# A change to a kernel

A Trainium2 kernel in raw Bass. Each change is traced through the code before it is run; then its result is given, and at the end why.

## The inputs

From the reference program:

~~~python
D_MODEL = 2048
BATCH = 1
SEQ = 512
DEPTH = 2
HEAD_DIM = 128
N_MIX_HEADS = 8
GDN_QK_HEADS = 4
MIX_WIDTH = N_MIX_HEADS * HEAD_DIM
GDN_QK_WIDTH = GDN_QK_HEADS * HEAD_DIM
N_MEM = 256
MEM_HEADS = 4
MEM_WIDTH = MEM_HEADS * HEAD_DIM
CONV_WIDTH = 4
GDN_CHUNK = 64
SB_BLOCK = 128
SB_SUB = 32
PEER_HEADS = 4
PEER_NKEYS = 128
PEER_EXPERTS = PEER_NKEYS * PEER_NKEYS
PEER_QDIM = 256
PEER_HALF = PEER_QDIM // 2
PEER_HALF_TOPK = 16
PEER_TOPK = 8
PEER_BLOCK = 128
N_MIXERS = 2
N_GDN_LAYERS = (DEPTH + 1) // 2
N_SB_LAYERS = DEPTH // 2
DN_ALPHA = (2.0 * DEPTH) ** 0.25
DN_BETA = (8.0 * DEPTH) ** -0.25
LN_EPS = 1e-5
RMS_EPS = 1e-6
GDN_CONV_CH = 2 * GDN_QK_WIDTH + MIX_WIDTH
GDN_IN = 2 * GDN_QK_WIDTH + 2 * MIX_WIDTH + 2 * N_MIX_HEADS + MEM_WIDTH
SB_IN = 3 * MIX_WIDTH + MEM_WIDTH
kernel_name = 'hybrid_gdn_stickbreak_peer_deepnorm'
~~~

The reference program's inputs, by name, type and shape:

~~~text
x: float32 [1, 512, 2048]
mem: float32 [1, 256, 2048]
gdn_w_in: float32 [1, 2048, 3600]
gdn_conv: float32 [1, 4, 2048]
gdn_a_log: float32 [1, 8]
gdn_dt_bias: float32 [1, 8]
gdn_onorm: float32 [1, 128]
sb_w_in: float32 [1, 2048, 3584]
mem_w_kv: float32 [2, 2048, 1024]
w_out: float32 [2, 1536, 2048]
ln_mix_g: float32 [2, 2048]
ln_mix_b: float32 [2, 2048]
peer_w_q: float32 [2, 2048, 1024]
peer_keys: float32 [2, 2, 128, 128]
peer_u: float32 [2, 16384, 2048]
peer_v: float32 [2, 16384, 2048]
ln_ffn_g: float32 [2, 2048]
ln_ffn_b: float32 [2, 2048]
~~~

## The kernel

This version passes the check below. Parts that the changes do not touch are left out, as marked.

~~~python
from contextlib import ExitStack
import concourse.bass as bass
from concourse import mybir
F32 = mybir.dt.float32
U32 = mybir.dt.uint32
ALU = mybir.AluOpType
ACT = mybir.ActivationFunctionType
AX_X = mybir.AxisListType.X
P = 128
CHUNK = 64
SUB = 4
WCOLS = 256
RING = 3
DIAGS = 3
GROUP = 8
HALF_TOPK = 16
TOPK = 8
# ... lines 18 to 21 left out
def build(nc, x, mem, gdn_w_in, gdn_conv, gdn_a_log, gdn_dt_bias, gdn_onorm, sb_w_in, mem_w_kv, w_out,
          ln_mix_g, ln_mix_b, peer_w_q, peer_keys, peer_u, peer_v, ln_ffn_g, ln_ffn_b, out):
    _, S, D = x.shape
# ... lines 25 to 28 left out
    TU = 2
# ... lines 30 to 34 left out
    PH = peer_w_q.shape[2] // (2 * P)
    NK = peer_keys.shape[2]
    NE = peer_u.shape[1]
    SLOTS = PH * TOPK
    KO = w_out.shape[1] // P
    ALPHA = (2.0 * DEPTH) ** 0.25
    SCALE = float(P) ** -0.5
    assert (S, D, DEPTH, NMEM, T, H, MH, PH, NK) == (512, 2048, 2, 256, 256, 8, 4, 4, 128)
    UNITS = [(l, f) for l in range(DEPTH) for f in range(HALVES)]
    NPROJ = 14
    NOUT = D // WCOLS
# ... lines 46 to 54 stand in the diff
    def plan_norm(kind, u):
        for c in range(4):
            plan("norm_g", kind, u, c)
# ... lines 58 to 63 stand in the diff
            load("mem", l, user=("memT", l, 7))
            for j in range(8):
# ... lines 66 to 121 stand in the diff
        def sb(name, shape, dt=F32):
            return ctx.enter_context(nc.sbuf_tensor(name, shape, dt))
        def sem(name):
            return ctx.enter_context(nc.semaphore(name))
        acc = ctx.enter_context(nc.psum_tensor("acc", [P, 4, 512], F32))
# ... lines 127 to 129 left out
        W = sb("W", [P, 2, KT * WCOLS])
# ... lines 131 to 207 left out
        gate = sb("gate", [P, 2, TU, SLOTS])
        idx = sb("idx", [P, 2, TU, SLOTS], U32)
        hdot = sb("hdot", [P, 2, GROUP])
        gel = sb("gel", [P, 2, GROUP])
        coef = sb("coef", [P, 2, GROUP])
# ... lines 213 to 269 left out
        def norm_index(kind, u):
            if kind == 0:
                return u if u < HALVES else 2 * u - HALVES + 1
            return 2 * u + HALVES if u < HALVES else 2 * HALVES * (DEPTH - 1) + u
        def bank(*name):
            return banks[:, PLAN[name] % BANKS, :]
# ... lines 276 to 279 left out
        def _(sp):
# ... lines 281 to 291 left out
            def weights(*name):
                m = LOADS[name]
                if m >= 2:
                    full(sp, *USER[m - 2])
# ... lines 296 to 300 left out
                else:
                    if what == "kv":
                        src = mem_w_kv[a, :, WCOLS * name[2]:WCOLS * (name[2] + 1)]
                    elif what == "proj":
# ... lines 305 to 319 left out
            for name in LOADS:
# ... lines 321 to 329 left out
        def _(pool):
# ... lines 331 to 357 left out
            def gather(ring, rows, landed, used, u, k):
                n = u * TU * SLOTS + k
                if n >= RING:
                    pool.wait_ge(used, n - RING + 1)
                t, s = k // SLOTS, k % SLOTS
                pool.indirect_dma_start(ring[:, n % RING, :], None, rows,
# ... lines 364 to 373 stand in the diff
                                    link(pool.memset(sbmask[:, :, :], 1.0))
                                    pool.affine_select(out=sbmask[:, :, :], in_=sbmask[:, :, :], compare_op=ALU.is_gt, fill=0.0,
                                                       base=0, pattern=[[-P, 2], [1, T]], channel_multiplier=-1
                                                       ).then_inc(sbmask_made, 1)
# ... lines 378 to 384 stand in the diff
            order = [0]
            def group(*name):
# ... lines 387 to 392 stand in the diff
            def done(ins):
                ins.then_inc(group_done, 1)
            def weights(*name):
                m = LOADS[name]
                pe.wait_ge(w_landed[m % 2], 16 * (m // 2 + 1))
# ... lines 398 to 410 left out
            def norm(kind, u):
                l = UNITS[u][0]
                for c in range(4):
                    for v, name in enumerate(("norm_g", "norm_b")):
                        ps = group(name, kind, u, c)
                        for i in range(2):
                            r = 8 * (4 * kind + 2 * v + l) + 2 * c + i
# ... lines 418 to 420 left out
            def x_transposes(u, which):
# ... lines 422 to 433 left out
                was_read(pe, "xT", u, which, 5)
                was_read(pe, "xT", u, which, 4)
                was_read(pe, "xT", u, which, 7)
                was_read(pe, "xT", u, which, 6)
            def project(u):
                l = UNITS[u][0]
                for w in range(NPROJ):
                    ps = group("proj", u, w)
                    tokens = l % 2 == 1 and 8 <= w < 12
                    (by_token if tokens else by_feature)(ps, weights("proj", u, w), xT, KT)
            def memory_kv(l):
                m = LOADS[("mem", l)]
                pe.wait_ge(w_landed[m % 2], 16 * (m // 2 + 1))
                rows = W[:, m % 2, :].rearrange("p (t d) -> p t d", t=2)
                for j in range(8):
                    ps = sub(group("memT", l, j))
                    for i in range(SUB):
                        last = pe.transpose(ps[:, i, :], rows[:, j // 4, ((j % 4) * SUB + i) * P:((j % 4) * SUB + i + 1) * P],
                                            ident[:, :])
                    done(last)
                for j in range(4, 8):
                    was_read(pe, "memT", l, j)
                for w in range(NKV):
                    ps = group("kv", l, w)
                    (by_feature if w < NKV // 2 else by_token)(ps, weights("kv", l, w), xT, KT)
            def deltanet(u):
                f = UNITS[u][1]
                ps = group("ba", u)
# ... lines 462 to 467 left out
                ps = group("gcum", u)
# ... lines 469 to 474 left out
                ps = group("rows", u)
# ... lines 476 to 478 left out
                for i in range(4):
                    pe.wait_ge(squared, 4 * f + i + 1)
                    done(pe.matmul(group("l2", u, i), ones[:, :], sq[i % 2], start=True, stop=True))
                for j in range(HQ):
                    delta_heads(u, j)
            def delta_heads(u, j):
                f = UNITS[u][1]
                gj = HQ * f + j
                if j == 0:
                    pe.wait_ge(qk_normed, 4 * f + 4)
                    was_read(pe, "rows", u)
                ps = sub(group("ktok", u, j))
# ... lines 491 to 493 left out
                ps = sub(group("vtok", u, j))
# ... lines 495 to 497 left out
                for s, base in (("bcb", 0), ("bcg", H)):
# ... lines 499 to 505 left out
                ps = sub(group("seg", u, j))
# ... lines 507 to 509 left out
                ps = sub(group("kq", u, j))
# ... lines 511 to 514 left out
                was_read(pe, "bcb", u, j)
                ps = sub(group("kk", u, j))
# ... lines 517 to 525 left out
                was_read(pe, "T0", u, j)
                for n in range(len(LEVELS)):
# ... lines 528 to 534 left out
                    was_read(pe, "P", u, j, n)
                    ps = sub(group("TP", u, j, n))
# ... lines 537 to 539 left out
                    ps = sub(group("PU", u, j, n))
# ... lines 541 to 543 left out
                was_read(pe, "PU", u, j, len(LEVELS) - 1)
# ... lines 545 to 553 left out
                was_read(pe, "u", u, j)
                was_read(pe, "w", u, j)
                was_read(pe, "bcg", u, j)
# ... lines 557 to 584 left out
                done(pe.matmul(group("oss", u, j), ones[:, :], Pm, start=True, stop=True))
            def scratch_banks(u, j):
                n = PLAN[("o", u, j)]
# ... lines 588 to 590 left out
            def stick_breaking(u):
                f = UNITS[u][1]
                nb = f + 1
                for h in range(H):
                    for b in range(nb):
                        ps = sub(group("z", u, h, b), 2)
                        if h == 0 and b == 0:
                            for w in range(10, 14):
                                was_read(pe, "proj", u, w)
# ... lines 600 to 604 left out
                    for b in range(nb):
                        ps = sub(group("later", u, h, b), 2)
# ... lines 607 to 612 left out
                    ps = group("sbo", u, h)
# ... lines 614 to 616 left out
            def memory_attention(u):
                for m in range(MH):
                    ps = sub(group("ms", u, m), 2)
# ... lines 620 to 623 left out
                    ps = sub(group("mpT", u, m))
# ... lines 625 to 628 left out
                    was_read(pe, "mpT", u, m)
                    ps = group("mo", u, m)
# ... lines 631 to 633 left out
            def out_projection(u):
                for w in range(NOUT):
                    ps = group("out", u, w)
                    if w == 0:
                        was_read(pe, "mo", u, MH - 1)
# ... lines 639 to 641 left out
                        else:
                            was_read(pe, "sbo", u, H - 1)
                    by_token(ps, weights("out", u, w), mixT, KO)
            def queries(u):
                for w in range(NQRY):
                    by_feature(group("qry", u, w), weights("qry", u, w), xT, KT)
                for t in range(TU):
                    for i in range(2):
                        ps = sub(group("score", u, t, i))
                        if t == 0 and i == 0:
                            for w in range(NQRY):
                                was_read(pe, "qry", u, w)
# ... lines 654 to 658 left out
            def expert_slot(u, k):
                n = u * TU * SLOTS + k
                pe.wait_ge(diag_made, n + 1)
                pe.wait_ge(v_landed[n % RING], 16 * (n // RING + 1))
                if k % SLOTS == 0 and n:
                    pe.wait_ge(acc_read, n // SLOTS)
                for c in range(4):
# ... lines 666 to 671 stand in the diff
            for i in range(2 * DEPTH):
                last = pe.transpose(ps[:, i, :], UR[:, 0, i * P:i * P + P], ident[:, :])
            done(last)
            def mix(u):
                l, f = UNITS[u]
# ... lines 677 to 683 left out
                memory_attention(u)
                out_projection(u)
                norm(0, u)
                x_transposes(u, 1)
# ... lines 688 to 700 stand in the diff
                ins.then_inc(s, 1)
                act.wait_ge(s, counts[s.name])
# ... lines 703 to 709 stand in the diff
                read(act.activation(dst, src, func, scale=scale), *name)
            def x_copies(u, which):
                if which == 0 and u:
                    act.wait_ge(routed, TU * u)
# ... lines 714 to 716 left out
            def memory_kv(l, u):
# ... lines 718 to 722 left out
                for w in range(NKV):
                    if w < NKV // 2:
                        copy_out(KM[:, 2 * w:2 * w + 2, :], "kv", l, w, shape=2)
                    else:
                        c = WCOLS * (w - NKV // 2)
                        copy_out(VM[:, :, c:c + WCOLS], "kv", l, w, shape=2)
            def project(u):
                l, f = UNITS[u]
                if l % 2 == 1:
                    for w in range(NPROJ):
                        if w < 4:
                            copy_out(qT[:, 2 * w:2 * w + 2, :], "proj", u, w, scale=SCALE, shape=2)
                        elif w < 8:
                            copy_out(sbkT[:, 2 * w - 8:2 * w - 6, f * T:f * T + T], "proj", u, w, shape=2)
                        elif w < 12:
                            c = WCOLS * (w - 8)
                            copy_out(sbv[:, TU * f:TU * f + TU, c:c + WCOLS], "proj", u, w, shape=2)
                        else:
                            copy_out(qmT[:, 2 * w - 24:2 * w - 22, :], "proj", u, w, shape=2)
# ... lines 742 to 746 left out
                for w in range(NPROJ):
                    if w < 8:
                        if w >= 2:
                            act.wait_ge(conv_made, 8 * f + w - 1)
                        copy_out(convin[:, w % 2, :, 3:3 + T], "proj", u, w, shape=2)
                        if w:
                            silu(w - 1)
                    elif w < 12:
                        if w == 8:
                            silu(7)
                        copy_out(zT[:, 2 * w - 16:2 * w - 14, :], "proj", u, w, func=ACT.Silu, shape=2)
                    else:
                        copy_out(qmT[:, 2 * w - 24:2 * w - 22, :], "proj", u, w, shape=2)
            def power(dst, src, scale):
                link(act.activation(dst, src, ACT.Ln, scale=scale, bias=eps[:, 1:2]))
                return act.activation(dst, dst, ACT.Exp, scale=-0.5)
            def deltanet(u):
                f = UNITS[u][1]
# ... lines 765 to 779 stand in the diff
                inverse(u, 3)
                for j in range(HQ):
# ... lines 782 to 793 stand in the diff
                gj = HQ * f + j
                if gj:
                    act.wait_ge(o_gated, 2 * gj)
                for i in range(SUB):
# ... lines 798 to 821 stand in the diff
                nb = f + 1
                for h in range(H):
                    if h:
                        act.wait_ge(att_made, H * f + h)
                    for b in range(nb):
                        copy_out(sb_z[:, 2 * b:2 * b + 2, :], "z", u, h, b, shape=2)
                    act.wait_ge(softplus_in, H * f + h + 1)
                    e = sb_e[:, 0:2 * nb, :]
# ... lines 830 to 846 stand in the diff
                        if t == 0:
# ... lines 848 to 854 stand in the diff
                act.wait_ge(stats_made, norm_index(kind, u) + 1)
                link(act.activation(rstd[:, :, 0], mv[:, :, 1], ACT.Ln, bias=eps[:, 0:1]))
                act.activation(rstd[:, :, 1], rstd[:, :, 0], ACT.Exp, scale=-0.5).then_inc(rstd_made, 1)
            def queries(u):
                for w in range(NQRY):
                    copy_out(qryT[:, 2 * w:2 * w + 2, :], "qry", u, w, shape=2)
                for t in range(TU):
                    if t:
                        act.wait_ge(routed, TU * u + t)
                    for i in range(2):
                        copy_out(s_sb[:, SUB * i:SUB * i + SUB, :], "score", u, t, i, shape=SUB)
                    act.wait_ge(cdiff_made, TU * u + t + 1)
                    act.activation(cd[:, :, :], cd[:, :, :], ACT.Exp).then_inc(cexp_made, 1)
            def expert_gelu(u, kk):
                n = u * TU * SLOTS // GROUP + kk
                act.wait_ge(dot_made, GROUP * (n + 1))
                if n >= 2:
                    act.wait_ge(coef_made, n - 1)
                act.activation(gel[:, n % 2, :], hdot[:, n % 2, :], ACT.Gelu).then_inc(gelu_made, 1)
            def expert_diag(u, k):
                n = u * TU * SLOTS + k
                if k % GROUP == 0:
                    act.wait_ge(coef_made, n // GROUP + 1)
                if n >= DIAGS:
# ... lines 879 to 884 stand in the diff
            link(act.activation(nexp[:, :], nexp[:, :], ACT.Exp))
            def mix(u):
                l, f = UNITS[u]
                if u >= HALVES:
# ... lines 889 to 893 left out
                (deltanet if l % 2 == 0 else stick_breaking)(u)
                memory_attention(u)
                norm(0, u)
                x_copies(u, 1)
# ... lines 898 to 914 stand in the diff
                ins.then_inc(s, 1)
# ... lines 916 to 922 stand in the diff
                    return
                for w in range(8):
                    r = w % 2
                    if w >= 2:
                        dve.wait_ge(qkv_made, 8 * f + w - 1)
                    if f == 0:
# ... lines 929 to 935 stand in the diff
                            c, o = convw[:, 2 * w + b, i:i + 1], convout[:, r, b, :]
                            src = convin[:, r, b, i:i + T]
                            if i == 0:
                                ins = dve.tensor_scalar(o, src, c, None, ALU.mult)
                            else:
                                ins = dve.scalar_tensor_tensor(out=o, in0=src, scalar=c, in1=o, op0=ALU.mult, op1=ALU.add)
                            if i == 3 and b == 1:
                                link(ins, conv_made)
                            elif b == 1:
# ... lines 945 to 951 stand in the diff
                link(dve.scalar_tensor_tensor(out=gx[:, :, 0:H], in0=ga[:, :, :], scalar=-1.0, in1=ga[:, :, :],
                                              op0=ALU.mult, op1=ALU.min), gate_in)
                dve.wait_ge(gate_exp, u + 1)
                link(dve.scalar_tensor_tensor(out=gl[:, :, :], in0=ga[:, :, :], scalar=0.0, in1=gl[:, :, :],
                                              op0=ALU.max, op1=ALU.add))
                link(dve.tensor_scalar(bg[:, :, 0:H], ge[:, :, H:2 * H], 1.0, None, ALU.add))
# ... lines 958 to 964 stand in the diff
                    dve.wait_ge(inverse_norm, (4 + HQ) * f + i + 1)
                    a = R[:, 512 * i:512 * i + 512]
                    link(dve.scalar_tensor_tensor(out=a, in0=a, scalar=SCALE if i < 2 else 1.0, in1=rs[i % 2],
                                                  op0=ALU.mult, op1=ALU.mult), qk_normed)
                for j in range(HQ):
                    delta_heads(u, j)
# ... lines 971 to 977 stand in the diff
                    dve.tensor_scalar(sub(Kp)[:, i, :], ps[:, t, :], bexpg[:, t, h:h + 1], None, ALU.mult).then_inc(kv_scaled, 1) \
                        if i == 3 else dve.tensor_scalar(sub(Kp)[:, i, :], ps[:, t, :], bexpg[:, t, h:h + 1], None, ALU.mult)
                for i in range(SUB):
# ... lines 981 to 1010 stand in the diff
                    if not last:
                        link(dve.tensor_copy(mv[:, 0, 0:1], eps[:, 0:1]), inverse_made)
                        link(dve.tensor_copy(mv[:, 0, 0:1], eps[:, 0:1]), inverse_made)
# ... lines 1014 to 1020 stand in the diff
                    n = 4 * gj + c
                    dve.wait_ge(ws_done, n + 1)
# ... lines 1023 to 1029 stand in the diff
                        s = state[:, 2 * j + h, :]
                        x0 = 16 + H * (c % 2) + 2 * j + h
                        ins = dve.scalar_tensor_tensor(out=s, in0=s, scalar=eg[:, t, x0:x0 + 1], in1=scr[1][:, P * h:P * h + P],
# ... lines 1033 to 1039 stand in the diff
            def stick_breaking(u):
                f = UNITS[u][1]
                nb = f + 1
# ... lines 1043 to 1049 stand in the diff
                    link(dve.scalar_tensor_tensor(out=XT[:, 2048:2048 + 512 * nb], in0=XT[:, 0:512 * nb], scalar=0.0,
                                                  in1=XT[:, 1024:1024 + 512 * nb], op0=ALU.max, op1=ALU.add))
# ... lines 1052 to 1058 stand in the diff
                    m = sb_att[:, 2 * nb - 2:2 * nb, :]
# ... lines 1060 to 1069 stand in the diff
                    link(ins, mprob_made)
# ... lines 1071 to 1077 stand in the diff
            def norm(kind, u):
                t0 = TU * UNITS[u][1]
                for t in range(TU):
                    for c in range(4):
                        ins = dve.bn_stats(stats[:, t, c, :], X[:, t0 + t, 512 * c:512 * c + 512])
# ... lines 1083 to 1086 left out
                dve.wait_ge(rstd_made, norm_index(kind, u) + 1)
                for t in range(TU):
                    a = X[:, t0 + t, :]
                    ins = dve.tensor_scalar(a, a, mv[:, t, 0:1], rstd[:, t, 1:2], ALU.subtract, ALU.mult)
                link(ins)
# ... lines 1092 to 1106 stand in the diff
                    link(ins)
                    for b in G8:
                        dve.max_index(ti[:, b, 0:8], tv[:, b, 0:8], s_sb[:, b, :])
                        ins = dve.match_replace(s_wk[:, b, :], tv[:, b, 0:8], s_sb[:, b, :], -3.0e38)
                    link(ins)
# ... lines 1112 to 1134 left out
                    h3 = [P, SLOTS, HALF_TOPK]
# ... lines 1136 to 1153 left out
            def expert_dot(u, k):
                n = u * TU * SLOTS + k
                dve.wait_ge(u_landed[n % RING], 16 * (n // RING + 1))
                if k % GROUP == 0 and n // GROUP >= 2:
                    dve.wait_ge(gelu_made, n // GROUP - 1)
                a = UR[:, n % RING, :]
                gi = (n // GROUP) % 2
                dve.tensor_tensor_reduce(a, a, X[:, TU * UNITS[u][1] + k // SLOTS, :], 1.0, 0.0, ALU.mult, ALU.add,
                                         hdot[:, gi, k % GROUP:k % GROUP + 1]).then_inc(dot_made, 1)
            def expert_coef(u, kk):
                n = u * TU * SLOTS // GROUP + kk
                dve.wait_ge(gelu_made, n + 1)
                if n >= 2:
                    dve.wait_ge(diag_made, GROUP * (n - 1))
                t, s = kk * GROUP // SLOTS, kk * GROUP % SLOTS
                dve.tensor_tensor(coef[:, n % 2, :], gel[:, n % 2, :], gate[:, u % 2, t, s:s + GROUP], ALU.mult).then_inc(coef_made, 1)
            def expert_sum(u, t):
                n = TU * u + t
                dve.wait_ge(v_used, SLOTS * (n + 1))
                dve.wait_ge(dot_made, SLOTS * (n + 1))
                a = X[:, TU * UNITS[u][1] + t, :]
                dve.scalar_tensor_tensor(out=a, in0=a, scalar=ALPHA, in1=acc[:, :, :].rearrange("p c n -> p (c n)"),
                                         op0=ALU.mult, op1=ALU.add).then_inc(acc_read, 1)
                dve.wait_ge(acc_read, n + 1)
# ... lines 1178 to 1180 left out
            def mix(u):
                l, f = UNITS[u]
                if u >= HALVES:
                    norm(1, u - HALVES)
                project(u)
                (deltanet if l % 2 == 0 else stick_breaking)(u)
                memory_attention(u)
# ... lines 1188 to 1206 stand in the diff
def kernel(**inputs):
    import numpy as _np
    import concourse.bacc as _bacc
    from concourse import mybir as _mybir
    from concourse.bass_utils import run_bass_kernel_spmd as _run
    nc = _bacc.Bacc("TRN2", target_bir_lowering=False, num_devices=1)
    arrays, args = {}, []
    for name in _INS:
        a = _np.ascontiguousarray(inputs[name])
        arrays[f"in_{name}"] = a
        args.append(nc.dram_tensor(f"in_{name}", a.shape, _mybir.dt.from_np(a.dtype), kind="ExternalInput").ap())
    shape = inputs['x'].shape
    args.append(nc.dram_tensor("out_0", shape, _mybir.dt.float32, kind="ExternalOutput").ap())
# ... lines 1220 to 1222 left out
~~~

## The check

Each version is built for the chip and then run in the instruction-level simulator with its race detector on. The run must end, and the outputs must be finite and agree with the reference within bounds. A version can fail by a data race, a semaphore race, a deadlock, NaN or inf, wrong values, a read of memory that it has not written, or a refusal by the build. The simulator fills memory that was never written with NaN and refuses most reads of bytes that still belong to an earlier tile.

## Change 1, to the kernel above

~~~diff
--- before.py
+++ after.py
@@ -46,9 +46,10 @@
     NQRY = 2 * PH * P // WCOLS
     NKV = 2 * MH * P // WCOLS
     QM0 = 2 * HQ * P + 2 * H * P + 2 * H
-    PLAN, LOADS, USER = {}, {}, {}
-    def plan(*name):
+    PLAN, LOADS, USER, COSTS, FIRST = {}, {}, {}, [], []
+    def plan(*name, cost=1.0):
         PLAN[name] = len(PLAN)
+        COSTS.append(cost)
     def load(*name, user=None):
         LOADS[name] = len(LOADS)
         USER[LOADS[name]] = user or name
@@ -58,6 +59,7 @@
             plan("norm_b", kind, u, c)
     plan("keys", 0)
     for u, (l, f) in enumerate(UNITS):
+        FIRST.append(len(PLAN))
         if u >= HALVES:
             plan_norm(1, u - HALVES)
         if f == 0:
@@ -66,56 +68,81 @@
                 plan("memT", l, j)
             for w in range(NKV):
                 load("kv", l, w)
-                plan("kv", l, w)
+                plan("kv", l, w, cost=14.0)
         for j in range(8):
             plan("xT", u, 0, j)
         for w in range(NPROJ):
             load("proj", u, w)
-            plan("proj", u, w)
+            plan("proj", u, w, cost=14.0)
         if l % 2 == 0:
             for s in ("ba", "gcum", "rows"):
-                plan(s, u)
+                plan(s, u, cost=2.0)
             for i in range(4):
-                plan("l2", u, i)
+                plan("l2", u, i, cost=2.0)
             for j in range(HQ):
                 for s in ("ktok", "vtok", "bcb", "bcg", "seg", "kq", "kk", "T0"):
-                    plan(s, u, j)
+                    plan(s, u, j, cost=1.5)
                 for i in range(len(LEVELS)):
-                    plan("P", u, j, i)
-                    plan("TP", u, j, i)
-                    plan("PU", u, j, i)
+                    plan("P", u, j, i, cost=1.5)
+                    plan("TP", u, j, i, cost=1.5)
+                    plan("PU", u, j, i, cost=1.5)
                 plan("u", u, j)
                 plan("w", u, j)
-                plan("o", u, j)
-                plan("oss", u, j)
+                plan("o", u, j, cost=8.0)
+                plan("oss", u, j, cost=3.0)
         else:
             for h in range(H):
                 for b in range(f + 1):
-                    plan("z", u, h, b)
+                    plan("z", u, h, b, cost=1.5)
                 for b in range(f + 1):
-                    plan("later", u, h, b)
-                plan("sbo", u, h)
+                    plan("later", u, h, b, cost=3.5)
+                plan("sbo", u, h, cost=2.5 + f)
         for m in range(MH):
             plan("ms", u, m)
             plan("mpT", u, m)
             plan("mo", u, m)
         for w in range(NOUT):
             load("out", u, w)
-            plan("out", u, w)
+            plan("out", u, w, cost=10.5)
         plan_norm(0, u)
         for j in range(8):
             plan("xT", u, 1, j)
         for w in range(NQRY):
             load("qry", u, w)
-            plan("qry", u, w)
+            plan("qry", u, w, cost=14.0)
         for t in range(TU):
-            plan("score", u, t, 0)
+            plan("score", u, t, 0, cost=10.0)
             plan("score", u, t, 1)
+    FIRST.append(len(PLAN))
     for u in (len(UNITS) - HALVES, len(UNITS) - 1):
         plan_norm(1, u)
-    def full(eng, *name):
+    SLOT_COUNT = TU * SLOTS
+    STEPS = SLOT_COUNT + GROUP
+    STEPS_AT = {}
+    for u in range(1, len(UNITS)):
+        whole, so_far = sum(COSTS[FIRST[u]:FIRST[u + 1]]), 0.0
+        for n in range(FIRST[u], FIRST[u + 1]):
+            STEPS_AT[n] = (u - 1, int(STEPS * so_far / whole))
+            so_far += COSTS[n]
+    class Experts:
+        def __init__(self, step):
+            self.step, self.at = step, {}
+        def until(self, u, k):
+            for i in range(self.at.get(u, 0), k):
+                self.step(u, i)
+            self.at[u] = max(k, self.at.get(u, 0))
+        def before(self, *name):
+            if PLAN[name] in STEPS_AT:
+                self.until(*STEPS_AT[PLAN[name]])
+        def rest(self, u):
+            self.until(u, STEPS)
+    def full(eng, *name, experts=None):
+        if experts:
+            experts.before(*name)
         eng.wait_ge(group_done, PLAN[name] + 1)
-    def was_read(eng, *name):
+    def was_read(eng, *name, experts=None):
+        if experts:
+            experts.before(*name)
         n = PLAN[name]
         eng.wait_ge(bank_read[n % BANKS], n // BANKS + 1)
     with ExitStack() as ctx:
@@ -364,10 +391,8 @@
                                         bass.IndirectOffsetOnAxis(idx[:, u % 2, t, s:s + 1], 0)
                                         ).then_inc(landed[n % RING], 16)
             for u in range(len(UNITS)):
-                for kk in range(TU * SLOTS // GROUP + 1):
-                    for i in range(GROUP):
-                        k = kk * GROUP + i
-                        if k < TU * SLOTS:
+                for k in range(STEPS):
+                        if k < SLOT_COUNT:
                             if k % SLOTS == 0:
                                 pool.wait_ge(routed, TU * u + k // SLOTS + 1)
                                 if k == 0 and u == HALVES - 1:
@@ -378,7 +403,7 @@
                             if u == 0 and k == 0:
                                 was_read(pool, "keys", 0)
                             gather(UR, u_rows, u_landed, dot_made, u, k)
-                        if kk >= 1:
+                        if k >= GROUP:
                             gather(VR, v_rows, v_landed, v_used, u, k - GROUP)
         @block.tensor
         def _(pe):
@@ -387,6 +412,7 @@
                 n = PLAN[name]
                 assert n == order[0], (name, n, order[0])
                 order[0] += 1
+                experts.before(*name)
                 if n >= BANKS:
                     pe.wait_ge(bank_read[n % BANKS], n // BANKS)
                 return banks[:, n % BANKS, :]
@@ -666,6 +692,10 @@
                     last = pe.matmul(acc[:, c, :], diag[:, n % DIAGS, :], VR[:, n % RING, 512 * c:512 * c + 512],
                                      start=(k % SLOTS == 0), stop=(k % SLOTS == SLOTS - 1))
                 last.then_inc(v_used, 1)
+            def expert_step(u, k):
+                if k >= GROUP:
+                    expert_slot(u, k - GROUP)
+            experts = Experts(expert_step)
             pe.wait_ge(consts_made, 1)
             pe.wait_ge(small_landed, 16 * 13)
             ps = sub(group("keys", 0))
@@ -688,13 +718,18 @@
                 queries(u)
             for u in range(len(UNITS)):
                 mix(u)
-                for k in range(TU * SLOTS):
-                    expert_slot(u, k)
+                if u:
+                    experts.rest(u - 1)
             norm(1, len(UNITS) - 2)
+            experts.rest(len(UNITS) - 1)
             norm(1, len(UNITS) - 1)
         @block.scalar
         def _(act):
             counts = {}
+            def experts_full(eng, *name):
+                full(eng, *name, experts=experts)
+            def experts_read(eng, *name):
+                was_read(eng, *name, experts=experts)
             def link(ins, s=None):
                 s = act_step if s is None else s
                 counts[s.name] = counts.get(s.name, 0) + 1
@@ -703,7 +738,7 @@
             def read(ins, *name):
                 ins.then_inc(bank_read[PLAN[name] % BANKS], 1)
             def copy_out(dst, *name, cols=512, func=ACT.Copy, scale=1.0, shape=None):
-                full(act, *name)
+                experts_full(act, *name)
                 src = bank(*name)[:, 0:cols]
                 if shape:
                     src = sub(src, shape)
@@ -765,15 +800,15 @@
                 act.wait_ge(gate_in, u + 1)
                 link(act.activation(ge[:, :, :], gx[:, :, :], ACT.Exp))
                 act.activation(gl[:, :, :], ge[:, :, 0:H], ACT.Ln, bias=1.0).then_inc(gate_exp, 1)
-                full(act, "gcum", u)
+                experts_full(act, "gcum", u)
                 read(act.activation(eg[:, :, :], sub(bank("gcum", u)[:, 0:64], 2), ACT.Exp), "gcum", u)
-                full(act, "rows", u)
+                experts_full(act, "rows", u)
                 read(act.activation(bgT, bank("rows", u)[0:16, 0:T], ACT.Copy), "rows", u)
                 for i in range(4):
                     if i == 0:
                         act.wait_ge(qkv_made, 8 * f + 8)
                     else:
-                        full(act, "l2", u, i - 1)
+                        experts_full(act, "l2", u, i - 1)
                     act.activation(sq[i % 2], R[:, 512 * i:512 * i + 512], ACT.Square).then_inc(squared, 1)
                     if i >= 1:
                         inverse(u, i - 1)
@@ -782,12 +817,12 @@
                     delta_heads(u, j)
             def inverse(u, i):
                 f = UNITS[u][1]
-                full(act, "l2", u, i)
+                experts_full(act, "l2", u, i)
                 if i >= 2:
                     act.wait_ge(qk_normed, 4 * f + i - 1)
                 ins = act.activation(rs[i % 2], bank("l2", u, i), ACT.Ln, bias=eps[:, 1:2])
                 read(ins, "l2", u, i)
-                was_read(act, "l2", u, i)
+                experts_read(act, "l2", u, i)
                 act.activation(rs[i % 2], rs[i % 2], ACT.Exp, scale=-0.5).then_inc(inverse_norm, 1)
             def delta_heads(u, j):
                 f = UNITS[u][1]
@@ -798,24 +833,24 @@
                     h, t = 2 * j + i // 2, i % 2
                     ins = act.activation(sub(seg_g)[:, i, :], tri_gt[:, :], ACT.Copy, scale=g[:, t, h:h + 1])
                 ins.then_inc(seg_made, 1)
-                full(act, "vtok", u, j)
+                experts_full(act, "vtok", u, j)
                 for i in range(SUB):
                     h, t = 2 * j + i // 2, i % 2
                     ins = act.activation(sub(Vp)[:, i, :], sub(bank("vtok", u, j))[:, i, :], ACT.Copy, scale=bg[:, t, h:h + 1])
                 read(ins, "vtok", u, j)
-                full(act, "seg", u, j)
+                experts_full(act, "seg", u, j)
                 read(act.activation(decay, bank("seg", u, j), ACT.Exp), "seg", u, j)
                 copy_out(Tm, "T0", u, j)
                 for n in range(len(LEVELS)):
                     copy_out(Pm, "P", u, j, n)
                 copy_out(u_sb, "u", u, j)
                 copy_out(wT, "w", u, j)
-                full(act, "o", u, j)
+                experts_full(act, "o", u, j)
                 act.activation(Pm, bank("o", u, j), ACT.Square).then_inc(o_gated, 1)
                 read(act.activation(o_sb, bank("o", u, j), ACT.Copy), "o", u, j)
-                full(act, "oss", u, j)
+                experts_full(act, "oss", u, j)
                 read(act.activation(Lm, bank("oss", u, j), ACT.Ln, scale=1.0 / P, bias=eps[:, 1:2]), "oss", u, j)
-                was_read(act, "oss", u, j)
+                experts_read(act, "oss", u, j)
                 act.activation(Lm, Lm, ACT.Exp, scale=-0.5).then_inc(inverse_norm, 1)
             def stick_breaking(u):
                 f = UNITS[u][1]
@@ -830,17 +865,17 @@
                     link(act.activation(e, e, ACT.Exp))
                     act.activation(e, e, ACT.Ln, bias=1.0).then_inc(softplus_ln, 1)
                     for b in range(nb):
-                        was_read(act, "later", u, h, b)
+                        experts_read(act, "later", u, h, b)
                     a = sb_att[:, 0:2 * nb, :]
                     act.activation(a, a, ACT.Exp).then_inc(att_exp, 1)
                     copy_out(mixT[:, h, :], "sbo", u, h, cols=T)
             def memory_attention(u):
                 for m in range(MH):
-                    full(act, "ms", u, m)
+                    experts_full(act, "ms", u, m)
                     act.wait_ge(mmax_made, MH * u + m + 1)
                     ps = sub(bank("ms", u, m), 2)
                     if m:
-                        full(act, "mpT", u, m - 1)
+                        experts_full(act, "mpT", u, m - 1)
                     for t in range(TU):
                         ins = act.activation(mem_p[:, t, :], ps[:, t, :], ACT.Exp, scale=SCALE, bias=nmax[:, m % 2, t:t + 1],
                                              accum_out=msum[:, m % 2, t:t + 1])
@@ -848,7 +883,7 @@
                             link(ins)
                     read(ins, "ms", u, m)
                     if m:
-                        full(act, "mo", u, m - 1)
+                        experts_full(act, "mo", u, m - 1)
                     copy_out(mem_pT[:, :, :], "mpT", u, m, shape=2)
                     copy_out(mixT[:, H + m, :], "mo", u, m, cols=T)
             def norm(kind, u):
@@ -879,6 +914,12 @@
                     act.wait_ge(v_used, n - DIAGS + 1)
                 act.activation(diag[:, n % DIAGS, :], ident[:, :], ACT.Copy,
                                scale=coef[:, (n // GROUP) % 2, k % GROUP:k % GROUP + 1]).then_inc(diag_made, 1)
+            def expert_step(u, k):
+                if k >= GROUP:
+                    expert_diag(u, k - GROUP)
+                if k % GROUP == GROUP - 1 and k < SLOT_COUNT:
+                    expert_gelu(u, k // GROUP)
+            experts = Experts(expert_step)
             act.wait_ge(consts_made, 1)
             act.wait_ge(small_landed, 16 * 13)
             copy_out(keysT[:, :, :], "keys", 0, shape=4)
@@ -898,17 +939,18 @@
                 queries(u)
             for u in range(len(UNITS)):
                 mix(u)
-                for kk in range(TU * SLOTS // GROUP + 1):
-                    if kk:
-                        for i in range(GROUP):
-                            expert_diag(u, (kk - 1) * GROUP + i)
-                    if kk < TU * SLOTS // GROUP:
-                        expert_gelu(u, kk)
+                if u:
+                    experts.rest(u - 1)
             norm(1, len(UNITS) - 2)
+            experts.rest(len(UNITS) - 1)
             norm(1, len(UNITS) - 1)
         @block.vector
         def _(dve):
             counts = {}
+            def experts_full(eng, *name):
+                full(eng, *name, experts=experts)
+            def experts_read(eng, *name):
+                was_read(eng, *name, experts=experts)
             def link(ins, s=None):
                 s = dve_step if s is None else s
                 counts[s.name] = counts.get(s.name, 0) + 1
@@ -916,7 +958,7 @@
                 dve.wait_ge(s, counts[s.name])
             def read(ins, *name):
                 ins.then_inc(bank_read[PLAN[name] % BANKS], 1)
-                was_read(dve, *name)
+                experts_read(dve, *name)
             def project(u):
                 l, f = UNITS[u]
                 if l % 2 == 1:
@@ -929,7 +971,7 @@
                         link(dve.memset(convin[:, r, :, 0:3], 0.0))
                     else:
                         link(dve.tensor_copy(convin[:, r, :, 0:3], hist[:, 2 * w:2 * w + 2, :]))
-                    was_read(dve, "proj", u, w)
+                    experts_read(dve, "proj", u, w)
                     link(dve.tensor_copy(hist[:, 2 * w:2 * w + 2, :], convin[:, r, :, T:T + 3]))
                     for i in range(4):
                         for b in range(2):
@@ -945,7 +987,7 @@
                                 link(ins)
             def deltanet(u):
                 f = UNITS[u][1]
-                full(dve, "ba", u)
+                experts_full(dve, "ba", u)
                 ps = sub(bank("ba", u)[:, 0:32], 2)
                 link(dve.tensor_tensor(ga[:, :, :], ps[:, :, H:2 * H], dtb[:, None, :].to_broadcast([P, TU, H]), ALU.add))
                 read(dve.tensor_scalar(gx[:, :, H:2 * H], ps[:, :, 0:H], -1.0, 80.0, ALU.mult, ALU.min), "ba", u)
@@ -958,7 +1000,7 @@
                 link(dve.reciprocal(bg[:, :, 0:H], bg[:, :, 0:H]))
                 link(dve.scalar_tensor_tensor(out=g[:, :, :], in0=gl[:, :, :], scalar=-1.0,
                                               in1=nexp[:, None, :].to_broadcast([P, TU, H]), op0=ALU.mult, op1=ALU.mult), g_made)
-                was_read(dve, "gcum", u)
+                experts_read(dve, "gcum", u)
                 link(dve.tensor_tensor(bexpg[:, :, :], bg[:, :, 0:H], eg[:, :, 0:H], ALU.mult))
                 link(dve.tensor_copy(bg[:, :, H:2 * H], eg[:, :, 0:H]), rows_made)
                 for i in range(4):
@@ -971,7 +1013,7 @@
             def delta_heads(u, j):
                 f = UNITS[u][1]
                 gj = HQ * f + j
-                full(dve, "ktok", u, j)
+                experts_full(dve, "ktok", u, j)
                 ps = sub(bank("ktok", u, j))
                 for i in range(SUB):
                     h, t = 2 * j + i // 2, i % 2
@@ -981,30 +1023,30 @@
                     h, t = 2 * j + i // 2, i % 2
                     ins = dve.tensor_scalar(sub(Kd)[:, i, :], ps[:, t, :], eg[:, t, H + h:H + h + 1], None, ALU.mult)
                 read(ins, "ktok", u, j)
-                full(dve, "bcb", u, j)
+                experts_full(dve, "bcb", u, j)
                 k2 = qT[:, HQ + j:HQ + j + 1, :].to_broadcast([P, 2, T])
                 q2 = qT[:, j:j + 1, :].to_broadcast([P, 2, T])
                 read(dve.tensor_tensor(sub(kbT, 2), k2, sub(bank("bcb", u, j), 2), ALU.mult), "bcb", u, j)
-                full(dve, "bcg", u, j)
+                experts_full(dve, "bcg", u, j)
                 read(dve.tensor_tensor(sub(qgT, 2), q2, sub(bank("bcg", u, j), 2), ALU.mult), "bcg", u, j)
-                was_read(dve, "seg", u, j)
+                experts_read(dve, "seg", u, j)
                 four = [P, SUB, P]
                 link(dve.tensor_tensor(sub(decay), sub(decay), tri_le[:, None, :].to_broadcast(four), ALU.mult))
-                full(dve, "kq", u, j)
+                experts_full(dve, "kq", u, j)
                 for h in range(2):
                     ins = dve.tensor_tensor(sub(aqkT)[:, 2 * h:2 * h + 2, :], sub(bank("kq", u, j))[:, 0:2, :],
                                             sub(decay)[:, 2 * h:2 * h + 2, :], ALU.mult)
                 read(ins, "kq", u, j)
-                full(dve, "kk", u, j)
+                experts_full(dve, "kk", u, j)
                 read(dve.tensor_tensor(MT, bank("kk", u, j), decay, ALU.mult), "kk", u, j)
                 link(dve.tensor_tensor(sub(Lm), sub(MT), lvl[:, 0:1, :].to_broadcast(four), ALU.mult), aqk_made)
                 link(dve.scalar_tensor_tensor(out=sub(U), in0=sub(Lm), scalar=-1.0, in1=ident[:, None, :].to_broadcast(four),
                                               op0=ALU.mult, op1=ALU.add), inverse_made)
                 for n in range(len(LEVELS)):
                     if n:
-                        full(dve, "P", u, j, n - 1)
+                        experts_full(dve, "P", u, j, n - 1)
                     link(dve.tensor_tensor(sub(Lm), sub(MT), lvl[:, n + 1:n + 2, :].to_broadcast(four), ALU.mult), level_made)
-                    full(dve, "PU", u, j, n)
+                    experts_full(dve, "PU", u, j, n)
                     last = n == len(LEVELS) - 1
                     read(dve.tensor_tensor(Tm, Tm, bank("TP", u, j, n), ALU.subtract), "TP", u, j, n)
                     read(dve.tensor_tensor(U, U, bank("PU", u, j, n), ALU.subtract), "PU", u, j, n)
@@ -1014,7 +1056,7 @@
                     else:
                         link(dve.tensor_copy(mv[:, 0, 0:1], eps[:, 0:1]), inverse_made)
                 dve.tensor_copy(mv[:, 0, 0:1], eps[:, 0:1]).then_inc(kv_scaled, 1)
-                was_read(dve, "u", u, j)
+                experts_read(dve, "u", u, j)
                 scr = [banks[:, (PLAN[("o", u, j)] + i) % BANKS, :] for i in (1, 2)]
                 for c in range(2 * TU):
                     t, lo = c // 2, CHUNK * (c % 2)
@@ -1023,7 +1065,7 @@
                     us = u_sb.rearrange("p (h t v) -> p h t v", h=2, t=TU)[lo:lo + CHUNK, :, t, :]
                     link(dve.tensor_tensor(vnew[lo:lo + CHUNK, :, :], us, sub(scr[0][:, 0:2 * P], 2)[lo:lo + CHUNK], ALU.subtract), vnew_made)
                     if c == 2 * TU - 1:
-                        full(dve, "o", u, j)
+                        experts_full(dve, "o", u, j)
                     else:
                         dve.wait_ge(ds_done, 3 * gj + c + 1)
                     for h in range(2):
@@ -1033,7 +1075,7 @@
                                                        op0=ALU.mult, op1=ALU.add)
                     link(ins, state_made)
                 dve.wait_ge(inverse_norm, (4 + HQ) * f + 4 + j + 1)
-                was_read(dve, "o", u, j)
+                experts_read(dve, "o", u, j)
                 link(dve.scalar_tensor_tensor(out=o_sb, in0=o_sb, scalar=onorm[:, 0:1], in1=Lm, op0=ALU.mult, op1=ALU.mult))
                 link(dve.tensor_tensor(MIX[:, 2 * j * T:(2 * j + 2) * T], o_sb, R[:, 5120 + 2 * j * T:5120 + (2 * j + 2) * T], ALU.mult))
                 dve.tensor_copy(mv[:, 0, 0:1], eps[:, 0:1]).then_inc(o_gated, 1)
@@ -1043,7 +1085,7 @@
                 dve.wait_ge(sbmask_made, 1)
                 for h in range(H):
                     for b in range(nb):
-                        was_read(dve, "z", u, h, b)
+                        experts_read(dve, "z", u, h, b)
                     link(dve.scalar_tensor_tensor(out=XT[:, 1024:1024 + 512 * nb], in0=XT[:, 0:512 * nb], scalar=-1.0,
                                                   in1=XT[:, 0:512 * nb], op0=ALU.mult, op1=ALU.min), softplus_in)
                     dve.wait_ge(softplus_ln, H * f + h + 1)
@@ -1052,7 +1094,7 @@
                     m = sb_sp[:, 2 * nb - 2:2 * nb, :]
                     link(dve.tensor_tensor(m, m, sbmask[:, :, :], ALU.mult), softplus_made)
                     for b in range(nb):
-                        full(dve, "later", u, h, b)
+                        experts_full(dve, "later", u, h, b)
                         read(dve.tensor_tensor(sb_att[:, 2 * b:2 * b + 2, :], sb_z[:, 2 * b:2 * b + 2, :],
                                                sub(bank("later", u, h, b), 2), ALU.subtract), "later", u, h, b)
                     dve.wait_ge(att_exp, H * f + h + 1)
@@ -1060,10 +1102,10 @@
                     link(dve.tensor_tensor(m, m, sbmask[:, :, :], ALU.mult), att_made)
             def memory_attention(u):
                 for m in range(MH):
-                    full(dve, "ms", u, m)
+                    experts_full(dve, "ms", u, m)
                     link(dve.tensor_reduce(nmax[:, m % 2, :], sub(bank("ms", u, m), 2), AX_X, ALU.max))
                     link(dve.tensor_scalar(nmax[:, m % 2, :], nmax[:, m % 2, :], -SCALE, None, ALU.mult), mmax_made)
-                    was_read(dve, "ms", u, m)
+                    experts_read(dve, "ms", u, m)
                     link(dve.reciprocal(msum[:, m % 2, :], msum[:, m % 2, :]))
                     for t in range(TU):
                         ins = dve.tensor_scalar(mem_p[:, t, :], mem_p[:, t, :], msum[:, m % 2, t:t + 1], None, ALU.mult)
@@ -1071,7 +1113,7 @@
             def out_projection(u):
                 t0 = TU * UNITS[u][1]
                 for w in range(NOUT):
-                    full(dve, "out", u, w)
+                    experts_full(dve, "out", u, w)
                     a = X[:, t0:t0 + TU, WCOLS * w:WCOLS * (w + 1)]
                     read(dve.scalar_tensor_tensor(out=a, in0=a, scalar=ALPHA, in1=sub(bank("out", u, w), 2),
                                                   op0=ALU.mult, op1=ALU.add), "out", u, w)
@@ -1092,15 +1134,15 @@
                 for c in range(4):
                     a = X[:, t0:t0 + TU, 512 * c:512 * c + 512]
                     for name, op in (("norm_g", ALU.mult), ("norm_b", ALU.add)):
-                        full(dve, name, kind, u, c)
+                        experts_full(dve, name, kind, u, c)
                         v = banks[:, PLAN[(name, kind, u, c)] % BANKS:PLAN[(name, kind, u, c)] % BANKS + 1, :]
                         read(dve.tensor_tensor(a, a, v.to_broadcast([P, TU, 512]), op), name, kind, u, c)
                 link(dve.tensor_copy(mv[:, 0, 0:1], eps[:, 0:1]), x_normed)
             def queries(u):
                 l = UNITS[u][0]
                 for t in range(TU):
-                    was_read(dve, "score", u, t, 0)
-                    was_read(dve, "score", u, t, 1)
+                    experts_read(dve, "score", u, t, 0)
+                    experts_read(dve, "score", u, t, 1)
                     G8 = range(2 * PH)
                     for b in G8:
                         ins = dve.max(tv[:, b, 0:8], s_sb[:, b, :])
@@ -1188,19 +1230,22 @@
                 out_projection(u)
                 norm(0, u)
                 queries(u)
+            def expert_step(u, k):
+                if k % GROUP == 0 and k:
+                    expert_coef(u, k // GROUP - 1)
+                if k < SLOT_COUNT:
+                    expert_dot(u, k)
+                if k >= SLOTS and (k - GROUP) % SLOTS == 0 and k > GROUP:
+                    expert_sum(u, (k - GROUP) // SLOTS - 1)
+                if k == STEPS - 1:
+                    expert_sum(u, TU - 1)
+            experts = Experts(expert_step)
             for u in range(len(UNITS)):
                 mix(u)
-                for kk in range(TU * SLOTS // GROUP + 1):
-                    if kk < TU * SLOTS // GROUP:
-                        for i in range(GROUP):
-                            expert_dot(u, kk * GROUP + i)
-                            if i == 1 and kk:
-                                expert_coef(u, kk - 1)
-                    else:
-                        expert_coef(u, kk - 1)
-                    if kk and kk * GROUP % SLOTS == 0:
-                        expert_sum(u, kk * GROUP // SLOTS - 1)
+                if u:
+                    experts.rest(u - 1)
             norm(1, len(UNITS) - 2)
+            experts.rest(len(UNITS) - 1)
             norm(1, len(UNITS) - 1)
 _INS = ['x', 'mem', 'gdn_w_in', 'gdn_conv', 'gdn_a_log', 'gdn_dt_bias', 'gdn_onorm', 'sb_w_in', 'mem_w_kv', 'w_out',
         'ln_mix_g', 'ln_mix_b', 'peer_w_q', 'peer_keys', 'peer_u', 'peer_v', 'ln_ffn_g', 'ln_ffn_b']
~~~

### Trace

1. The hunks in order.
- Plan: `plan` takes `cost`; `COSTS`, `FIRST` and `STEPS_AT` map each group of unit u >= 1 to (u-1, step); class `Experts`; `full` and `was_read` take `experts`.
- Pool: the kk/i loop becomes `for k in range(STEPS)`; UR, VR, `routed`, `dot_made`, `v_used`.
- PE: `group` calls `experts.before(*name)`; step k runs `expert_slot(u, k - GROUP)`; `rest` follows mix and the last norm.
- ACT: `experts_full`/`experts_read` wrappers in copy_out, deltanet, inverse, delta_heads, stick_breaking, memory_attention; step k runs a diag and, at k % 8 == 7, a gelu; `rest`.
- DVE: the same wrappers throughout; step k runs coef, dot, sum; `rest`.

2. Constants. PH = 4 and TOPK = 8 give SLOTS = 32; TU = 2 gives SLOT_COUNT = 64 and STEPS = 72. Pool: k runs 0..71, the U gather for k < 64 and the V gather of k-8 for k >= 8. The old loop gave kk 0..8, i 0..7 with the same two gathers per k. The order is unchanged, so ring indices n % 3 and the waits `used, n - RING + 1` stand.

3. Do the expert steps alone, in lockstep, make progress? DVE step 8 runs coef(0), which waits `gelu_made` 1; ACT made that at step 7 after dots 0..7. ACT step 8 runs diag(0), waiting `coef_made` 1, from DVE step 8. PE step 8 runs slot 0, waiting `diag_made` 1 and the V landing. Middle trip, k = 40: DVE runs coef(4), dot(40) and sum(0), which waits `v_used` 32 from PE step 39; PE slot 32 waits `acc_read` 1. Last, k = 71: `expert_sum(u, 1)` waits `v_used` 64 and `dot_made` 64, met by PE step 71 and DVE step 63. When every engine can advance, the chain closes; PE and ACT steps at k each lean on ACT and DVE steps at no more than k.

4. Does X conflict? Unit u=1 mixes half 1 while experts of u=0 read and sum half 0. At u=2 `norm(1, 0)` writes half 0 after `experts.rest(0)`, while experts of u=1 use half 1. At the end `norm(1, 2)` follows `rest(2)` and `norm(1, 3)` follows `rest(3)`. `gate` and `idx` are indexed by u % 2, so queries(u) writes the other half from the one in use. The SBUF placement of UR and VR against mixer scratch stands in left-out lines and is not guessed at. `acc` is a PSUM tensor of its own.

5. The remaining question is the points at which each engine runs its steps. Inside `mix`, an engine runs steps only at a group it names. If it blocks on a plain semaphore first, the others may be waiting for its steps. For u=1 (l=0, f=1, so no kv and no norm 1) the costs before the DeltaNet groups are: 8 xT at 1 = 8; 14 proj at 14 = 196. So so_far is 8 + 13*14 = 190 at ("proj",1,13), and 204 at ("ba",1).

6. Whole for u=1: 8 + 196 + 3*2 + 4*2 + 4*(8*1.5 + 4.5*len(LEVELS) + 13) + MH*3 = 12 + out 84 + norm 8 + xT 8 + qry 56 + scores 22. LEVELS stands in a left-out line. Doubling blocks up to CHUNK = 64 after the `lvl` 0 step suggests five, making 598. Then proj 13 maps to int(72*190/598) = 22 and ba to int(72*204/598) = 24. With six levels whole is 616: 22 and 23. With four it is 580: 23 and 25. The gap 14*72/whole exceeds 1 for any whole below 1008, so ba always stands at least one step past proj 13, whatever small count LEVELS has.

7. What does ACT run before DeltaNet? Its last expert call in `project` is `copy_out(qmT[...], "proj", u, w, shape=2)` at w = 13, whose `experts_full` runs `until(0, 22)`: steps 0..21, diags for slots 0..13, so `diag_made` = 14. Then `deltanet(u)` starts with `f = UNITS[u][1]` and immediately `act.wait_ge(gate_in, u + 1)`, a plain wait for 2. ACT makes no call for "ba"; its next expert call is `experts_full(act, "gcum", u)`, after that wait. The call of deltanet directly follows left-out lines of `mix`, which hold the projection; the diff alters none of them, so no step can be added there beyond what `project` names.

8. Who increments `gate_in`? DVE, in `link(dve.scalar_tensor_tensor(out=gx[:, :, 0:H], ...), gate_in)`, once per DeltaNet unit; u=0 gave 1. For u=1 it follows `experts_full(dve, "ba", u)`, so it needs `group_done` to reach PLAN of ba + 1.

9. Who produces ba? PE: `ps = group("ba", u)`. Inside `group`, `experts.before(*name)` now runs first: `until(0, 24)`, steps 22 and 23. Step 22 is `expert_slot(0, 14)`, which executes `pe.wait_ge(diag_made, 15)`. Value on hand: 14. Diag 14 belongs to ACT step 22, which ACT would run only in `before("gcum")`, beyond `gate_in`.

10. Can anything break this ring? PE waits for ACT's diag 14; ACT waits for DVE's `gate_in` 2; DVE waits for PE's ba. The PE waits sit in its instruction stream before the ba matmul, so the matmul is never issued. Engine streams are in order apart from TensorE's LDWEIGHTS pull-ahead, which the Trainium skill's TensorE page limits to that, so no later matmul passes the wait. No other engine increments `diag_made`. For u=0 `STEPS_AT` holds no entry, hence unit 0 goes through; the stop comes in unit 1.

11. Could DVE be stuck there too? At ba it runs steps up to 23, dots 22 and 23, with no coef. Dot 23 needs U gather 23, issued behind V gather 14, which needs `v_used` 12, slot 11 at PE step 19, already run. DVE reaches its `group_done` wait and stays there.

12. Other places. DVE's `proj` steps are paced by `qkv_made` for the silu of w-2, with DVE already at the step of w-1; no ring is seen. At "o" DVE names the group only at the last chunk, while PE's place for it is in left-out lines; the Trainium skill does not bear on that, and it would be met later. In stick_breaking DVE's `sbmask_made` follows the Pool finishing unit 0 and `routed` 3, both available.

13. Weighing: the ring of steps 7 to 10 is certain on every schedule, since it rests on program order and fixed counts, and it precedes any doubt about later groups. Data hazards in steps 3 and 4 close. The forecast is a deadlock in unit 1, PE at `diag_made` 15, ACT at `gate_in` 2, DVE at group ba.

Verdict before the run: it deadlocks (chance of passing: 4 in 100).

### Result

The version deadlocked.

~~~text
DeadlockException: Deadlock detected!
simulate(): machine quiescent with 13 timeline(s) still parked — deadlock:
  Core 0: PE waits for ACT, ACT waits for DVE, DVE waits for PE.
  Core 0: PE is stuck at I-5035 (EventSemaphore, just before kernel.py:692): diag_made (Sem156) is 14 and must be >= 15. ACT I-10855 (Activation, kernel.py:915) would add 1, but comes 3 instructions after I-10851, where ACT is stuck; 241 more instructions would add to it.
  Core 0: ACT is stuck at I-10851 (Activation, kernel.py:801): gate_in (Sem116) is 1 and must be >= 2. DVE I-13366 (TensorScalarPtr, kernel.py:994) would add 1, but comes 2 instructions after I-13362, where DVE is stuck.
  Core 0: DVE is stu
~~~

## Trying a fix

Steps 7 to 10 found it: `diag_made` 14 under PE's 15, ACT's `gate_in` 1 under 2; the DVE line is cut. ACT must run ba's steps first. Plain waits on `stats_made`, `inverse_norm` and likely `ws_done` skip steps alike; each gets `experts.before` for its producing group.

~~~diff
--- before.py
+++ after.py
@@ -798,4 +798,5 @@
             def deltanet(u):
                 f = UNITS[u][1]
+                experts.before("ba", u)
                 act.wait_ge(gate_in, u + 1)
                 link(act.activation(ge[:, :, :], gx[:, :, :], ACT.Exp))
@@ -888,4 +889,6 @@
                     copy_out(mixT[:, H + m, :], "mo", u, m, cols=T)
             def norm(kind, u):
+                if kind == 0:
+                    experts.before("out", u, NOUT - 1)
                 act.wait_ge(stats_made, norm_index(kind, u) + 1)
                 link(act.activation(rstd[:, :, 0], mv[:, :, 1], ACT.Ln, bias=eps[:, 0:1]))
@@ -1005,4 +1008,5 @@
                 link(dve.tensor_copy(bg[:, :, H:2 * H], eg[:, :, 0:H]), rows_made)
                 for i in range(4):
+                    experts.before("l2", u, i)
                     dve.wait_ge(inverse_norm, (4 + HQ) * f + i + 1)
                     a = R[:, 512 * i:512 * i + 512]
@@ -1058,4 +1062,5 @@
                 dve.tensor_copy(mv[:, 0, 0:1], eps[:, 0:1]).then_inc(kv_scaled, 1)
                 experts_read(dve, "u", u, j)
+                experts.before("o", u, j)
                 scr = [banks[:, (PLAN[("o", u, j)] + i) % BANKS, :] for i in (1, 2)]
                 for c in range(2 * TU):
@@ -1075,4 +1080,5 @@
                                                        op0=ALU.mult, op1=ALU.add)
                     link(ins, state_made)
+                experts.before("oss", u, j)
                 dve.wait_ge(inverse_norm, (4 + HQ) * f + 4 + j + 1)
                 experts_read(dve, "o", u, j)
~~~

ACT now makes diag 14 before `gate_in`, so PE can issue ba. ACT runs the steps of all eight out groups before `stats_made`; DVE runs those of l2, o and oss before its plain waits. No semaphore count or buffer changes. Remaining risks are a plain wait in left-out lines and scratch that overlaps UR or VR, neither of which the deadlocked run could reach. The printed waits close, so a pass is more likely than not. Chance of passing: 77 in 100.

The patched version passed the check.

The run confirms the patch as a whole; it was not run on a chip. The patch cures the fault and undoes no line, but ACT and DVE may now hold mixer work for expert steps run earlier. No run tested a hunk alone, and the call for o rests on a guess at left-out lines. "neither of which the deadlocked run could reach" is too strong: expert steps 0 to 21 already ran beside unit 1's projections.

## Why change 1 failed

The deciding rule comes from the code: an engine must not enter a plain wait before it has run those of its own expert steps that the wait's producer, directly or through another engine, has to wait for first. Before the change the expert loops ran after `mix(u)`, so no expert wait stood ahead of a mixer matmul inside it.

The same rule bears on the other added calls. Between `("mo", 1, 3)` and `("out", 1, 7)` the costs add 74.5, about nine steps at a whole of 598. Without its call ACT would enter the `stats_made` wait that far short of the steps that PE runs before `("out", 1, 7)`, and PE would wait for diags that ACT had not made. The need for the l2, o and oss calls depends on where steps round, and the run does not separate them.

A chip would hang too: the Trainium skill's page on debugging hangs names an unsatisfiable set of semaphore waits as a cause.

The trace in hindsight. Steps 7 to 10 decided it and hold.

Step 11 is false in "runs steps up to 23, dots 22 and 23, with no coef". DVE's previous call was at proj 7, so_far 106, and int(72*106/598) = 12. At ba, with the five levels of step 6, it runs steps 12 to 23: dots 12 to 23 and, at step 16, `expert_coef(0, 1)`. The ring is unaffected.

Step 1 is false in "`rest` follows mix and the last norm": the last `rest` stands between the last two norms, as step 4 has it.

Step 6 guessed at LEVELS, left out. The count of 14 diags fits five or six and excludes four, which would give 15.

Step 12 looked at other places but passed over ACT's `stats_made` wait, where ACT names none of the out groups. It left the late naming of "o" open. The patched version names o before the chunk loop and passes, which does not show that the late naming alone would have failed.

Step 13 is too strong in "Data hazards in steps 3 and 4 close": step 3 traces waits, and step 4 leaves the placement of UR and VR open.

To carry over. When one engine's work is interleaved at named groups, check each plain semaphore wait between two of its named groups: if the producer, directly or through another engine, must first pass a step that needs the waiting engine's share of the interleaved work, the waiting engine has to run that share before the wait.
